# A change to a kernel

A Trainium2 kernel in raw Bass. Each change is traced through the code before it is run; then its result is given, and at the end why.

## The inputs

From the reference program:

~~~python
D_MODEL = 1024
BATCH = 1
SEQ = 2048
DEPTH = 1
DEC_BATCH = 1
DEC_SEQ = 512
PAST_LEN = 128
N_MIXERS = 4
D_FF = 4 * D_MODEL
EPS = 1e-6
POOL_WINDOWS = (2, 4, 8, 16)
N_POOL_GROUPS = len(POOL_WINDOWS)
POOL_GROUP = D_MODEL // N_POOL_GROUPS
CONV_WIDTH = 31
SGU_WIDTH = D_MODEL
SGU_HEADS = 4
SGU_HEAD_DIM = SGU_WIDTH // SGU_HEADS
SGU_CHUNK = 128
FNET_GROUPS = 4
FNET_GROUP = D_MODEL // FNET_GROUPS
N_POOL_LAYERS = (DEPTH - 0 + N_MIXERS - 1) // N_MIXERS
N_CONV_LAYERS = (DEPTH - 1 + N_MIXERS - 1) // N_MIXERS
N_SGU_LAYERS = (DEPTH - 2 + N_MIXERS - 1) // N_MIXERS
N_FNET_LAYERS = (DEPTH - 3 + N_MIXERS - 1) // N_MIXERS
kernel_name = "interleaved_pool_conv_sgu_fourier_encoder"
_drawn_inputs = setup_inputs
def setup_inputs(seed: int = 0) -> dict:
    key = jax.random.key(seed)
    ks = jax.random.split(key, 32)
    D = D_MODEL
    def nrm(k, shape, scale):
        return jax.random.normal(k, shape, jnp.float32) * scale
    def gain(k, shape):
        return 1.0 + 0.05 * jax.random.normal(k, shape, jnp.float32)
    return {
        "x_prompt": nrm(ks[0], (BATCH, SEQ, D), 1.0),
        "x_sample": nrm(ks[1], (DEC_BATCH, DEC_SEQ, D), 1.0),
        "norm_mix_g": gain(ks[2], (DEPTH, D)),
        "norm_mlp_g": gain(ks[3], (DEPTH, D)),
        "w_up": nrm(ks[4], (DEPTH, D, D_FF), D ** -0.5),
        "w_down": nrm(ks[5], (DEPTH, D_FF, D), D_FF ** -0.5),
        "final_norm_g": gain(ks[6], (D,)),
        "pool_w": nrm(ks[7], (N_POOL_LAYERS, N_POOL_GROUPS, POOL_GROUP, POOL_GROUP), POOL_GROUP ** -0.5),
        "pool_scale": gain(ks[8], (N_POOL_LAYERS, D)),
        "conv_w_in": nrm(ks[9], (N_CONV_LAYERS, D, 2 * D), D ** -0.5),
        "conv_b_in": nrm(ks[10], (N_CONV_LAYERS, 2 * D), 0.02),
        "conv_dw": nrm(ks[11], (N_CONV_LAYERS, CONV_WIDTH, D), CONV_WIDTH ** -0.5),
        "conv_dw_b": nrm(ks[12], (N_CONV_LAYERS, D), 0.02),
        "conv_ln_g": gain(ks[13], (N_CONV_LAYERS, D)),
        "conv_ln_b": nrm(ks[14], (N_CONV_LAYERS, D), 0.02),
        "conv_w_out": nrm(ks[15], (N_CONV_LAYERS, D, D), D ** -0.5),
        "conv_b_out": nrm(ks[16], (N_CONV_LAYERS, D), 0.02),
        "sgu_w_in": nrm(ks[17], (N_SGU_LAYERS, D, 2 * SGU_WIDTH), D ** -0.5),
        "sgu_b_in": nrm(ks[18], (N_SGU_LAYERS, 2 * SGU_WIDTH), 0.02),
        "sgu_ln_g": gain(ks[19], (N_SGU_LAYERS, SGU_WIDTH)),
        "sgu_ln_b": nrm(ks[20], (N_SGU_LAYERS, SGU_WIDTH), 0.02),
        "sgu_ws": nrm(ks[21], (N_SGU_LAYERS, SGU_HEADS, SGU_CHUNK, SGU_CHUNK), SGU_CHUNK ** -0.5),
        "sgu_bs": gain(ks[22], (N_SGU_LAYERS, SGU_HEADS, SGU_CHUNK)),
        "sgu_w_out": nrm(ks[23], (N_SGU_LAYERS, SGU_WIDTH, D), SGU_WIDTH ** -0.5),
        "sgu_b_out": nrm(ks[24], (N_SGU_LAYERS, D), 0.02),
        "fnet_w_out": nrm(ks[25], (N_FNET_LAYERS, D, D), D ** -0.5),
        "fnet_b_out": nrm(ks[26], (N_FNET_LAYERS, D), 0.02),
    }
def setup_inputs(seed=0):
    import zlib
    import numpy as np
    out = dict(_drawn_inputs(seed))
    spreads = {}
    factors = {}
    for name, (base, spread) in spreads.items():
        noise = np.random.default_rng([zlib.crc32(name.encode()), seed]).standard_normal(out[name].shape)
        drawn = base * np.exp(spread * noise) if base else spread * noise
        out[name] = __import__('jax').numpy.asarray(drawn.astype(out[name].dtype))
    for name, factor in factors.items():
        out[name] = (out[name] * factor).astype(out[name].dtype)
    return out
~~~

## The kernel

This version passes the check below. Parts that the changes do not touch are left out, as marked.

~~~python
from contextlib import ExitStack
import concourse.bass as bass
from concourse import mybir
from concourse.alu_op_type import AluOpType as ALU
P = 128
D = 1024
F = 4096
GT = 512
GROUPS = 5
EPS = 1e-6
WINDOWS = 4
WC = D // WINDOWS
CT = WC // P
HALO = 8
HT = GT + 2 * HALO
NORMS = GT // P + 1
DT = D // P
TT = GT // P
HALF = 512
NH = D // HALF
RING = 4
TURNS = CT + 1
FP = 4
PAIRS = F // (FP * P)
STEPS = GROUPS * PAIRS
UPS = STEPS * FP
FT = 2
P1, P5, P6, P3, P4, P7, P2 = range(7)
NP = 7
PRODUCTS = STEPS * NP
M_AT = {P5: 0, P6: 1, P1: 2, P2: 3, P3: 4, P4: 5, P7: 6}
A_SLOTS = 2
W_SLOTS = 3
W_MORE = 2
CACHED = PAIRS * NP
INNER = P - 2 * HALO
CUTS = [P - HALO + i * INNER for i in range(TT)]
OUT_AT = [0] + CUTS
OUT_N = [b - a for a, b in zip(OUT_AT, CUTS + [GT])]
ROW_AT = [0] + [c - HALO for c in CUTS]
ROW_N = [min(P, GT + HALO - at) for at in ROW_AT]
TILES = len(OUT_AT)
BAND = OUT_N[0]
TILE_ORDER = (0, 1, 4, 2, 3)
ACT_TILES = (0, 1, 4)
DVE_TILES = (2, 3)
LAST = GROUPS - 1
SLOTS = D // WC
WARM_UP = (20, 18)
FIRST = 0
FIRST_OUTS = WINDOWS * TT
STATS_STEP = 2
WINDOW_STEP = 3
MIXED_STEP = 7
SUM_STEPS = [sum(v + 2 for v in range(w)) for w in range(WINDOWS + 1)]
def end_order(g):
    return (0, 1, 2, 3) if g == LAST else (2, 3, 0, 1)
def is_boundary(n):
    return n > 0 and n % PAIRS == 0
def ring_turns():
    turns, at = {}, 0
    for n in range(STEPS + 1):
        for k in range(NP if n > 0 else 0):
            turns[NP * (n - 1) + k] = at
            at += 1
            if k == P7 and n < STEPS and pooled_window(n) is not None:
                for half in range(2):
                    turns[(*pooled_window(n), half)] = at
                    at += 1
    return turns
def pooled_window(n):
    g, w = n // PAIRS, n % PAIRS - WINDOW_STEP
    return (g + 1, w) if g < LAST and 0 <= w < WINDOWS else None
TURN = ring_turns()
def weight_slot(q):
    return q % W_SLOTS if q < CACHED else (3, 4, 2, 0, 1)[(q - CACHED) % (W_SLOTS + W_MORE)]
def slot_before(q):
    if q < CACHED:
        return q - W_SLOTS if q >= W_SLOTS else None
    return q - W_SLOTS - W_MORE if q >= CACHED + W_MORE else None
def build(nc, x, halos, w_up, w_down, pool_w, pool_scale, g_mix, g_mlp, g_fin, ends, bands, ident_in,
# ... lines 82 to 84 left out
    ACT = mybir.ActivationFunctionType
    pool_w_v = pool_w.rearrange("g (t p) e -> p (g t) e", p=P)
    ctx = ExitStack()
    with ctx:
        def sb(name, shape, dt=f32):
            return ctx.enter_context(nc.sbuf_tensor(name, shape, dt))
        def pb(name, shape):
            return ctx.enter_context(nc.psum_tensor(name, shape, f32))
        def sem(name):
            return ctx.enter_context(nc.semaphore(name))
        with ExitStack() as rooms:
            def room(name, shape, dt=f32):
                return rooms.enter_context(nc.sbuf_tensor(name, shape, dt))
# ... lines 98 to 103 left out
        with ExitStack() as rooms:
            pw_hi = rooms.enter_context(nc.sbuf_tensor("pw_hi", [P, WINDOWS * CT, WC], f32r))
            pw_lo = rooms.enter_context(nc.sbuf_tensor("pw_lo", [P, WINDOWS * CT, WC], f32r))
        with ExitStack() as rooms:
            w_more = rooms.enter_context(nc.sbuf_tensor("w_more", [P, W_MORE, 2, 2, HALF], f32r))
        wd_raw = sb("wd_raw", [P, FP, D])
        with ExitStack() as rooms:
            x1n = rooms.enter_context(nc.sbuf_tensor("x1n", [P, TT, D], f32))
        sums = [sb(f"sums{i}", [P, CT, HT]) for i in range(2)]
        dt_hi = sb("dt_hi", [P, CT, GT], f32r)
        dt_lo = sb("dt_lo", [P, CT, GT], f32r)
# ... lines 115 to 127 left out
        with ExitStack() as rooms:
            t_sum = rooms.enter_context(nc.sbuf_tensor("t_sum", [P, 2, HALF], f32))
# ... lines 130 to 134 left out
        eps = sb("eps", [P, NORMS])
# ... lines 136 to 142 left out
        me_m = sb("me_m", [P, TT])
        rs_m = sb("rs_m", [P, TT])
        ms_f = sb("ms_f", [P, TT])
        me_f = sb("me_f", [P, TT])
        rs_f = sb("rs_f", [P, TT])
        junk = dt_hi[:, :, :].rearrange("p c t -> p (c t)")
        m_flat = m_acc[:, :, :, :].rearrange("p k j e -> p (k j e)")
# ... lines 150 to 160 left out
        def first_out_bank(w, j):
            if w == 0:
                return (mix_ps if j < 2 else up_ps)[:, j % 2, :]
            return ring_ps[:, j, :]
        def h2_bank(m, d):
            if m is FIRST and d % 6 > 1:
                return ring_ps[:, d % 6 - 2, :]
            return mix_ps[:, d % (6 if m is FIRST else 2), :]
        def a_quad(n, r, k):
            return a_raw[:, n % 2, 2 * k:2 * k + 2, r * GT // 2:(r + 1) * GT // 2]
        def b_quad(k, h):
            return wd_raw[:, 2 * k:2 * k + 2, h * HALF:(h + 1) * HALF]
        def x_quad(r, h):
            return xr[:, 2 * r:2 * r + 2, h * HALF:(h + 1) * HALF]
        def product_sum(k):
            return m_acc[:, M_AT[k], :, :]
        def out_rows(j):
            r, i = j // 2, j % 2
            return m_acc[:, 3 + 2 * r:5 + 2 * r, i, :]
        def a_source(q):
            return {P5: s_sum[:, :, :], P6: s_sum[:, :, :], P3: s_sum[:, :, :], P7: s_sum[:, :, :],
                    P1: a_quad(q // NP, 0, 0), P4: a_quad(q // NP, 1, 1), P2: a_quad(q // NP, 0, 1)}[q % NP]
        def w_source(q):
            return {P5: t_sum[:, :, :], P6: t_sum[:, :, :], P4: t_sum[:, :, :],
                    P1: b_quad(0, 0), P3: b_quad(1, 1), P7: b_quad(0, 1), P2: b_quad(1, 0)}[q % NP]
        S_PLACE = {P5: 1, P6: 2, P3: 3, P7: 4}
        def w_operand(q):
            i = weight_slot(q)
            return w_slot[:, i, :, :, :] if i < W_SLOTS else w_more[:, i - W_SLOTS, :, :, :]
        def ring_pair(r):
            return ring_ps[:, 2 * (r % 2):2 * (r % 2) + 2, :]
# ... lines 192 to 216 left out
        ring_full = sem("ring_full")
        ring_read = sem("ring_read")
        combined = sem("combined")
        p4_begun = sem("p4_begun")
        first_full = sem("first_full")
        first_read = sem("first_read")
        xr_in = [sem(f"xr_in{j}") for j in range(TT)]
# ... lines 224 to 257 left out
        ms_f_done = sem("ms_f_done")
        me_f_done = sem("me_f_done")
        rs_f_done = sem("rs_f_done")
        final_done = sem("final_done")
        block = ctx.enter_context(nc.Block())
        def loads_of_slot(q):
            return sum(1 for p in range(CACHED, q + 1) if weight_slot(p) == weight_slot(q))
        def stores_of_slot(q):
            return sum(1 for p in range(min(q, CACHED)) if weight_slot(p) == weight_slot(q))
        def window_sums(engine, eng, w, ht, room, done_sem, done):
            src = ht
            for level in range(w + 1):
                shift = 2 ** level
                last = level == w
                first = HALO - 2 ** w
                n = GT + 2 ** (w + 1) - 2 * shift
                dst, to = room[level % 2], (2 ** w if last else 0)
                engine.tensor_tensor(dst[:, :, first + to:first + to + n], src[:, :, first:first + n],
                                     src[:, :, first + shift:first + shift + n], ALU.add).then_inc(done_sem, 1)
                done = done + 1
                eng.wait_ge(done_sem, done)
                src = dst
            ends_of = src[:, :, HALO:HALO + GT].rearrange("p c (a b) -> p c a b", b=HALO)
            both = ends_of[:, :, 0:GT // HALO:GT // HALO - 1, :]
            engine.tensor_tensor(both, both, end_scale[:, w, :, :, :], ALU.mult).then_inc(done_sem, 1)
        @block.sync
        def _(sp):
            def load_raw(n, k):
                if n > 0:
                    sp.wait_ge(w_lo_done, NP * (n - 1) + (P7 if k == 0 else P2) + 1)
                sp.dma_start(wd_raw[:, 2 * k:2 * k + 2, :], w_down[2 * n + k]).then_inc(raw_in[k], 16)
# ... lines 289 to 307 left out
            def load_rows(m):
                for j in range(TT):
                    sp.dma_start(xr[:, j, :], x[m, j * P:(j + 1) * P, :]).then_inc(xr_in[j], 16)
# ... lines 311 to 318 left out
            def load_pool_w(m, w):
                before = (m, w - 1) if w > 0 else (m - 1, WINDOWS - 1)
                if (*before, 1) in TURN:
                    sp.wait_ge(ring_full, TURN[(*before, 1)] + 1)
                sp.dma_start(pw_slot[:, :, :, :].rearrange("p s c e -> p (s c e)").bitcast(f32),
                             pw_cache[w]).then_inc(pw_slot_in, 16)
            def store(g):
                for i, j in enumerate(end_order(g)):
                    sp.wait_ge(final_done, TT * g + i + 1)
                    sp.dma_start(out[g, j * P:(j + 1) * P, :].rearrange("p (h e) -> p h e", h=NH),
                                 out_rows(j)).then_inc(out_moved, 16)
            x_rows = x.rearrange("g t d -> (g t) d")
            sp.dma_start(ident[:, :], ident_in).then_inc(ident_loaded, 16)
# ... lines 332 to 352 left out
            def step(n):
                q0 = NP * (n - 1)
                g, s = n // PAIRS, n % PAIRS
                mixes = g < LAST
                if mixes and s == STATS_STEP:
                    sp.wait_ge(ring_read, TURN[NP * PAIRS * g + P2] + 1)
                    sp.wait_ge(p4_begun, g + 1)
                    load_rows(g + 1)
                    load_halos(g + 1)
                    load_ends(g + 1)
                    load_pool_w(g + 1, 0)
                store_w(q0 + 3)
                load_w(q0 + 5)
                store_w(q0 + 4)
                load_w(q0 + 6)
                store_w(q0 + 5)
                load_w(q0 + 7)
                if 0 < n < PAIRS:
                    load_raw(n, 0)
                store_w(q0 + 6)
                load_w(q0 + 8)
                if 0 < n < PAIRS:
                    load_raw(n, 1)
                store_w(q0 + 7)
                load_w(q0 + 9)
                store_w(q0 + 8)
                load_w(q0 + 10)
                if mixes and WINDOW_STEP <= s < WINDOW_STEP + WINDOWS - 1:
                    load_pool_w(g + 1, s - WINDOW_STEP + 1)
                if is_boundary(n):
                    if n == PAIRS:
                        sp.wait_ge(w_lo_done, CACHED)
                        sp.dma_start(g_fin_b[:, :, :].rearrange("p h e -> p (h e)"),
                                     g_fin.partition_broadcast(P)).then_inc(g_fin_in, 16)
                    store(n // PAIRS - 1)
                store_w(q0 + 9)
                load_w(q0 + 11)
# ... lines 390 to 393 left out
        def _(act):
# ... lines 395 to 401 left out
            def split_wu(u):
                if u >= UPS:
                    return
                act.wait_ge(wu_in[u % FT], 16 * (u // FT + 1))
                if u >= FT:
                    act.wait_ge(up_done, u - FT + 1)
                nc.scalar.copy(wu_hi[:, u % FT, :, :], wu_raw[:, u % FT, :, :]).then_inc(wu_hi_done, 1)
                load_wu(u + 1)
            def split_w(q):
                if not 0 <= q < CACHED:
                    return
                n, k = q // NP, q % NP
                if k in (P5, P6, P4):
                    act.wait_ge(t_done, 4 * n + {P5: 1, P6: 3, P4: 4}[k])
                elif k == P7:
                    act.wait_ge(t_done, 4 * n + 2)
                else:
                    act.wait_ge(raw_in[0 if k == P1 else 1], 16 * (n + 1))
                if q >= W_SLOTS:
                    act.wait_ge(ring_full, TURN[slot_before(q)] + 1)
                    act.wait_ge(w_stored[weight_slot(q)], 16 * stores_of_slot(q))
                nc.scalar.copy(w_operand(q)[:, 0, :, :], w_source(q)).then_inc(w_hi_done, 1)
            def split_a(q):
                if not 0 <= q < PRODUCTS:
                    return
                n, k = q // NP, q % NP
                if k in S_PLACE:
                    act.wait_ge(s_done, 4 * n + S_PLACE[k])
                act.wait_ge(sq_done, FP * n + (2 if k == P1 else FP))
                if q >= A_SLOTS:
                    act.wait_ge(ring_full, TURN[q - A_SLOTS] + 1)
                nc.scalar.copy(a_slot[:, q % A_SLOTS, 0, :, :], a_source(q)).then_inc(a_hi_done, 1)
            def activate(u):
                n, f = u // FP, u % FP
                a = a_raw[:, n % 2, f, :]
                act.wait_ge(up_done, u + 1)
                if n >= 2:
                    act.wait_ge(a_lo_done, NP * (n - 1))
                nc.scalar.activation(a, up_ps[:, u % FT, :], ACT.Relu).then_inc(relu_done, 1)
                act.wait_ge(relu_done, u + 1)
                nc.scalar.activation(a, a, ACT.Square).then_inc(sq_done, 1)
            def mean_square(src, dst, rows=P, squares=junk):
                return nc.scalar.activation(squares[0:rows, :], src, ACT.Square, scale=D ** -0.5, accum_out=dst)
# ... lines 445 to 471 left out
            def split_pooled(m, w):
                act.wait_ge(diff_done, WINDOWS * (m - 1) + w + 1)
                nc.scalar.copy(dt_hi[:, :, :], sums[w % 2][:, :, HALO:HALO + GT]).then_inc(dt_hi_done, 1)
            def mixed_stats(m):
                act.wait_ge(ring_read, TURN[(m, WINDOWS - 1, 1)] + 1)
                for j in range(TT):
                    if j > 0:
                        act.wait_ge(ms_m_done, TT * (m - 1) + j)
                    mean_square(xr[:, j, :], ms_m[:, j:j + 1]).then_inc(ms_m_done, 1)
            def norm_mixed(m):
                act.wait_ge(rs_m_done, m)
                for j in range(TT):
                    nc.scalar.activation(x1n[:, j, :], xr[:, j, :], ACT.Copy,
                                         scale=rs_m[:, j:j + 1]).then_inc(x1n_done, 1)
            def split_h2(m, d):
                act.wait_ge(transposed, DT * m + d + 1)
                nc.scalar.activation(h2_hi[:, d, :], h2_bank(m, d), ACT.Copy,
                                     scale=g_mlp_c[:, d:d + 1]).then_inc(h2_hi_done, 1)
            def final_stats(g, r):
                squares = dt_hi[:, :, :]
                if r == 0:
                    act.wait_ge(combined, NP * g + 4)
                    act.wait_ge(ring_read, TURN[NP * (PAIRS * (g + 1) - 1) + P2] + 1)
                else:
                    act.wait_ge(combined, NP * (g + 1))
                for j in (2 * r, 2 * r + 1):
                    i = end_order(g).index(j)
                    if i > 0:
                        act.wait_ge(ms_f_done, TT * g + i)
                    nc.scalar.activation(squares, out_rows(j), ACT.Square, scale=D ** -0.5,
                                         accum_out=ms_f[:, j:j + 1]).then_inc(ms_f_done, 1)
            act.wait_ge(const_set, 3)
            mean_square(eps[:, 0:1], warm[:, :], squares=warm_square)
            for i in ACT_TILES:
# ... lines 506 to 554 left out
            def step(n):
                q0 = NP * (n - 1)
                g, s = n // PAIRS, n % PAIRS
                mixes, w = g < LAST, s - WINDOW_STEP
                windows = mixes and 0 <= w < WINDOWS
                if windows:
                    keep_turned(g + 1, w)
                activate(4 * n)
                split_wu(4 * n + 2)
                split_a(q0 + 2)
                split_w(q0 + 3)
                split_a(q0 + 3)
                split_w(q0 + 4)
                if windows:
                    keep_turned_halos(g + 1, w)
                if mixes and s == MIXED_STEP:
                    mixed_stats(g + 1)
                activate(4 * n + 1)
                split_wu(4 * n + 3)
                split_a(q0 + 4)
                split_w(q0 + 5)
                split_a(q0 + 5)
                split_w(q0 + 6)
                if mixes and s == STATS_STEP:
                    row_stats(g + 1)
                if windows:
                    split_pooled(g + 1, w)
                if mixes and s == MIXED_STEP:
                    norm_mixed(g + 1)
                activate(4 * n + 2)
                split_wu(4 * n + 4)
                split_a(q0 + 6)
                split_w(q0 + 7)
                split_a(q0 + 7)
                split_w(q0 + 8)
                if mixes and 0 <= s - STATS_STEP < WINDOWS:
                    norm_rows(g + 1, s - STATS_STEP)
                activate(4 * n + 3)
                split_wu(4 * n + 5)
                split_a(q0 + 8)
                split_w(q0 + 9)
            def boundary(n):
# ... lines 597 to 604 left out
                split_h2(g, 4)
                split_h2(g, 5)
                split_a(q0 + P3)
                split_w(q0 + P4)
                split_a(q0 + P4)
                split_h2(g, 6)
                split_h2(g, 7)
                split_w(q0 + P7)
                split_a(q0 + P7)
                split_w(q0 + P2)
                activate(4 * n)
                split_wu(4 * n + 2)
# ... lines 617 to 631 left out
                    step(n)
            for k in range(2, NP):
                split_a(NP * (STEPS - 1) + k)
            final_stats(LAST, 0)
            final_stats(LAST, 1)
        @block.vector
        def _(dve):
            def split_wu(u):
                if u >= UPS:
                    return
                dve.wait_ge(wu_hi_done, u + 1)
                nc.vector.tensor_tensor(wu_lo[:, u % FT, :, :], wu_raw[:, u % FT, :, :],
                                        wu_hi[:, u % FT, :, :].bitcast(f32), ALU.subtract).then_inc(wu_lo_done, 1)
            def split_w(q):
                if not 0 <= q < CACHED:
                    return
                hi, lo = (w_operand(q)[:, s, :, :] for s in range(2))
                dve.wait_ge(w_hi_done, q + 1)
                nc.vector.tensor_tensor(lo, w_source(q), hi.bitcast(f32), ALU.subtract).then_inc(w_lo_done, 1)
            def split_a(q):
                if not 0 <= q < PRODUCTS:
                    return
                i = q % A_SLOTS
                dve.wait_ge(a_hi_done, q + 1)
                nc.vector.tensor_tensor(a_slot[:, i, 1, :, :], a_source(q), a_slot[:, i, 0, :, :].bitcast(f32),
                                        ALU.subtract).then_inc(a_lo_done, 1)
            def sum_w(n, k):
                if n >= PAIRS:
                    return
                t = t_sum[:, :, :]
                if k == P5:
                    dve.wait_ge(raw_in[0], 16 * (n + 1))
                    if n > 0:
                        dve.wait_ge(w_lo_done, NP * (n - 1) + P4 + 1)
                    nc.vector.tensor_tensor(t, b_quad(0, 1), b_quad(0, 0), ALU.subtract).then_inc(t_done, 1)
                elif k == P7:
                    dve.wait_ge(raw_in[1], 16 * (n + 1))
                    dve.wait_ge(t_done, 4 * n + 1)
                    nc.vector.tensor_tensor(b_quad(0, 1), b_quad(1, 1), b_quad(0, 1), ALU.subtract).then_inc(t_done, 1)
                elif k == P6:
                    dve.wait_ge(w_lo_done, NP * n + P5 + 1)
                    dve.wait_ge(t_done, 4 * n + 2)
                    nc.vector.tensor_tensor(t, b_quad(1, 1), t, ALU.subtract).then_inc(t_done, 1)
                elif k == P4:
                    dve.wait_ge(w_lo_done, NP * n + P6 + 1)
                    dve.wait_ge(t_done, 4 * n + 3)
                    nc.vector.tensor_tensor(t, t, b_quad(1, 0), ALU.subtract).then_inc(t_done, 1)
            def sum_a(n, k):
                if not 0 <= n < STEPS:
                    return
                s = s_sum[:, :, :]
                before = {P5: NP * (n - 1) + P7, P6: NP * n + P5, P3: NP * n + P6, P7: NP * n + P3}[k]
                if before >= 0:
                    dve.wait_ge(a_lo_done, before + 1)
                if k == P5:
                    dve.wait_ge(sq_done, FP * (n + 1))
                    nc.vector.tensor_tensor(s, a_quad(n, 1, 0), a_quad(n, 1, 1), ALU.add).then_inc(s_done, 1)
                elif k == P6:
                    dve.wait_ge(s_done, 4 * n + 1)
                    nc.vector.tensor_tensor(s, s, a_quad(n, 0, 0), ALU.subtract).then_inc(s_done, 1)
                elif k == P3:
                    dve.wait_ge(s_done, 4 * n + 2)
                    nc.vector.tensor_tensor(s, a_quad(n, 0, 1), s, ALU.subtract).then_inc(s_done, 1)
                elif k == P7:
                    nc.vector.tensor_tensor(s, a_quad(n, 0, 0), a_quad(n, 1, 0), ALU.subtract).then_inc(s_done, 1)
            def evict(q):
                n, k = q // NP, q % NP
                g, s = n // PAIRS, n % PAIRS
                r = TURN[q]
                dst, src = product_sum(k), ring_pair(r)
                if s == 0 and g > 0 and k == P3:
                    dve.wait_ge(out_moved, 16 * TT * g)
                if s == PAIRS - 1 and k in (P7, P2):
                    dve.wait_ge(combined, NP * g + {P2: 1, P7: 5}[k])
                dve.wait_ge(ring_full, r + 1)
                if s == 1 and k == P4:
                    dve.wait_ge(p4_begun, g + 1)
                if s > 0:
                    nc.vector.tensor_tensor(dst, src, dst, ALU.add).then_inc(ring_read, 1)
                elif k in (P5, P6, P1):
                    nc.vector.tensor_copy(dst, src).then_inc(ring_read, 1)
                elif k == P4:
                    nc.vector.tensor_tensor(dst, src, x_quad(1, 0), ALU.subtract).then_inc(ring_read, 1)
                    dve.wait_ge(ring_read, r + 1)
                    nc.vector.tensor_tensor(dst, dst, x_quad(1, 1), ALU.add).then_inc(p4_begun, 1)
                else:
                    rest = {P3: x_quad(0, 1), P7: x_quad(1, 1), P2: x_quad(0, 0)}[k]
                    nc.vector.tensor_tensor(dst, src, rest, ALU.add).then_inc(ring_read, 1)
            def combine(g, i):
                q0 = NP * (PAIRS * (g + 1) - 1)
                p1, p2, p3, p4, p5, p6, p7 = (product_sum(k) for k in (P1, P2, P3, P4, P5, P6, P7))
                if i == 1:
                    dve.wait_ge(ring_read, TURN[q0 + P1] + 1)
                    nc.vector.tensor_tensor(p2, p2, p1, ALU.add).then_inc(combined, 1)
                elif i == 2:
                    dve.wait_ge(ring_read, TURN[q0 + P6] + 1)
                    nc.vector.tensor_tensor(p6, p6, p1, ALU.add).then_inc(combined, 1)
                elif i == 3:
                    dve.wait_ge(ring_read, TURN[q0 + P3] + 1)
                    nc.vector.tensor_tensor(p3, p3, p5, ALU.add).then_inc(combined, 1)
                elif i == 4:
                    dve.wait_ge(combined, NP * g + 3)
                    nc.vector.tensor_tensor(p3, p3, p6, ALU.add).then_inc(combined, 1)
                elif i == 5:
                    dve.wait_ge(combined, NP * g + 2)
                    nc.vector.tensor_tensor(p7, p7, p6, ALU.add).then_inc(combined, 1)
                elif i == 6:
                    dve.wait_ge(ring_read, TURN[q0 + P7] + 1)
                    nc.vector.tensor_tensor(p4, p7, p4, ALU.subtract).then_inc(combined, 1)
                elif i == 7:
                    dve.wait_ge(combined, NP * g + 6)
                    nc.vector.tensor_tensor(p7, p7, p5, ALU.add).then_inc(combined, 1)
            def add_pooled(m, w):
                c = slice(w * WC, (w + 1) * WC)
                for half in range(2):
                    r = TURN[(m, w, half)]
                    rows = xr[:, 2 * half:2 * half + 2, c]
                    dve.wait_ge(ring_full, r + 1)
                    nc.vector.tensor_tensor(rows, ring_pair(r)[:, :, 0:WC], rows, ALU.add).then_inc(ring_read, 1)
            def first_add_pooled(w):
                c = slice(w * WC, (w + 1) * WC)
                for j in range(TT):
                    dve.wait_ge(first_full, TT * w + j + 1)
                    nc.vector.tensor_tensor(xr[:, j, c], first_out_bank(w, j)[:, 0:WC], xr[:, j, c],
                                            ALU.add).then_inc(first_read, 1)
            def subtract_own(m, w):
                dve.wait_ge(summed, SUM_STEPS[WINDOWS] * (m - 1) + SUM_STEPS[w + 1])
                s = sums[w % 2][:, :, HALO:HALO + GT]
                nc.vector.scalar_tensor_tensor(s, s, 0.5 ** (w + 1), ht[:, :, HALO:HALO + GT],
                                               ALU.mult, ALU.subtract).then_inc(diff_done, 1)
            def split_pooled(m, w):
                dve.wait_ge(dt_hi_done, WINDOWS * (m - 1) + w + 1)
                nc.vector.tensor_tensor(dt_lo[:, :, :], sums[w % 2][:, :, HALO:HALO + GT],
                                        dt_hi[:, :, :].bitcast(f32), ALU.subtract).then_inc(dt_lo_done, 1)
            def split_h2(m, d):
                dve.wait_ge(h2_hi_done, DT * m + d + 1)
                nc.vector.scalar_tensor_tensor(h2_lo[:, d, :], h2_bank(m, d), g_mlp_c[:, d:d + 1],
                                               h2_hi[:, d, :].bitcast(f32),
                                               ALU.mult, ALU.subtract).then_inc(h2_lo_done, 1)
            def finish(g):
                dve.wait_ge(g_fin_in, 16)
                for i, j in enumerate(end_order(g)):
                    dve.wait_ge(rs_f_done, TT * g + i + 1)
                    nc.vector.scalar_tensor_tensor(out_rows(j), out_rows(j), rs_f[:, j:j + 1], g_fin_b[:, :, :],
                                                   ALU.mult, ALU.mult).then_inc(final_done, 1)
            nc.vector.memset(power[:, :], -0.5).then_inc(const_set, 1)
            nc.vector.memset(eps[:, :], EPS).then_inc(const_set, 1)
            nc.vector.memset(ms_x[:, :], 1.0).then_inc(const_set, 1)
            dve.wait_ge(const_set, 3)
            def scale_band(i):
                dve.wait_ge(band_in[min(i, 1)], 16)
                dve.wait_ge(first_rs_done, TILE_ORDER.index(i) + 1)
                nc.vector.tensor_scalar(band_x[:, i, :, 0:OUT_N[i]], band[:, min(i, 1), :, 0:OUT_N[i]],
                                        rs_x[:, i:i + 1], None, ALU.mult).then_inc(band_scaled[i], 1)
            scale_band(0)
            scale_band(1)
# ... lines 788 to 828 left out
            def step(n):
                q0 = NP * (n - 1)
                g, s = n // PAIRS, n % PAIRS
                w = s - WINDOW_STEP
                windows = g < LAST and 0 <= w < WINDOWS
                split_wu(4 * n + 2)
                if n > 0:
                    evict(q0 + P1)
                    split_a(q0 + P6)
                    sum_a(n - 1, P3)
                    split_w(q0 + P3)
                    evict(q0 + P5)
                    split_a(q0 + P3)
                    sum_a(n - 1, P7)
                    split_w(q0 + P4)
                split_wu(4 * n + 3)
                if n > 0:
                    evict(q0 + P6)
                    split_a(q0 + P4)
                    split_w(q0 + P7)
                    evict(q0 + P3)
                    split_a(q0 + P7)
                    split_w(q0 + P2)
                if windows:
                    subtract_own(g + 1, w)
                    split_pooled(g + 1, w)
                split_wu(4 * n + 4)
                if n > 0:
                    evict(q0 + P4)
                    split_a(q0 + P2)
                    evict(q0 + P7)
                sum_w(n, P5)
                split_w(q0 + NP + P1)
                split_a(q0 + NP + P1)
                if windows:
                    add_pooled(g + 1, w)
                split_w(q0 + NP + P5)
                sum_w(n, P7)
                sum_w(n, P6)
                split_wu(4 * n + 5)
                sum_a(n, P5)
                if n > 0:
                    evict(q0 + P2)
                split_a(q0 + NP + P5)
                if not is_boundary(n + 1):
                    sum_a(n, P6)
                    split_w(q0 + NP + P6)
                    sum_w(n, P4)
            def boundary(n):
# ... lines 878 to 891 left out
                split_h2(g, 4)
                split_h2(g, 5)
                split_a(q0 + P3)
                evict(q0 + P6)
                split_w(q0 + P4)
                split_h2(g, 6)
                split_h2(g, 7)
                sum_a(n - 1, P7)
                split_a(q0 + P4)
                split_w(q0 + P7)
                evict(q0 + P3)
                split_a(q0 + P7)
                split_w(q0 + P2)
                for i in range(1, 5):
                    combine(g - 1, i)
                split_wu(4 * n + 2)
                evict(q0 + P4)
                split_a(q0 + P2)
                combine(g - 1, 5)
                evict(q0 + P7)
                split_wu(4 * n + 3)
                split_a(q0 + NP + P1)
                combine(g - 1, 6)
                combine(g - 1, 7)
                evict(q0 + P2)
                split_wu(4 * n + 4)
# ... lines 918 to 929 left out
            evict(q0 + P1)
            split_a(q0 + P6)
            sum_a(STEPS - 1, P3)
            combine(LAST, 1)
            evict(q0 + P5)
            split_a(q0 + P3)
            sum_a(STEPS - 1, P7)
            evict(q0 + P6)
            split_a(q0 + P4)
            combine(LAST, 2)
            evict(q0 + P3)
            split_a(q0 + P7)
            combine(LAST, 3)
            split_a(q0 + P2)
            combine(LAST, 4)
            evict(q0 + P4)
            combine(LAST, 5)
            evict(q0 + P7)
            evict(q0 + P2)
            combine(LAST, 6)
            combine(LAST, 7)
            finish(LAST)
        @block.gpsimd
        def _(pool):
            def rms(ms, me, rs, width, me_sem, count, rs_sem, add=None):
                nc.gpsimd.tensor_tensor(me, ms, eps[:, 0:width] if add is None else add, ALU.add).then_inc(me_sem, 1)
                pool.wait_ge(me_sem, count)
                nc.gpsimd.tensor_tensor(rs, me, power[:, 0:width], ALU.pow).then_inc(rs_sem, 1)
            def row_rms(m):
                pool.wait_ge(ms_x_done, NORMS * m)
                rms(ms_x[:, :], me_x[:, :], rs_x[:, :], NORMS, me_x_done, m, rs_x_done)
            def mixed_rms(m):
                pool.wait_ge(ms_m_done, TT * m)
                rms(ms_m[:, :], me_m[:, :], rs_m[:, :], TT, me_m_done, WINDOWS + 1 + m, rs_m_done)
            def final_rms(g):
                for i, j in enumerate(end_order(g)):
                    c = slice(j, j + 1)
                    pool.wait_ge(ms_f_done, TT * g + i + 1)
                    rms(ms_f[:, c], me_f[:, c], rs_f[:, c], 1, me_f_done, TT * g + i + 1, rs_f_done)
            def next_sums(m, w):
                pool.wait_ge(ends_in, 16 * m)
                pool.wait_ge(ht_done, TURNS * (WINDOWS * (m - 1) + w + 1))
                window_sums(nc.gpsimd, pool, w, ht, sums, summed,
                            SUM_STEPS[WINDOWS] * (m - 1) + SUM_STEPS[w])
            pool.wait_ge(const_set, 3)
            for k, i in enumerate(TILE_ORDER):
                c = slice(i, i + 1)
                pool.wait_ge(first_ms_done[i], 1)
                rms(ms_x[:, c], me_x[:, c], rs_x[:, c], 1, first_me_done, k + 1, first_rs_done)
            for w in range(WINDOWS):
                part = slice(w * CT, (w + 1) * CT)
                pool.wait_ge(pool_hi, w + 1)
                nc.gpsimd.tensor_tensor(pw_lo[:, part, :], pw_raw[:, part, :], pw_hi[:, part, :].bitcast(f32),
                                        ALU.subtract).then_inc(pool_lo, 1)
            def split_first_wu(u):
                pool.wait_ge(wu_hi_done, u + 1)
                nc.gpsimd.tensor_tensor(wu_lo[:, u, :, :], wu_raw[:, u, :, :], wu_hi[:, u, :, :].bitcast(f32),
                                        ALU.subtract).then_inc(wu_lo_done, 1)
            split_first_wu(0)
            for i in range(WINDOWS - 1):
                pool.wait_ge(ms_part_done, TT * (i + 1))
                if i > 0:
                    pool.wait_ge(me_m_done, i)
                nc.gpsimd.tensor_tensor(me_m[:, :], ms_part[:, i, :], me_m[:, :] if i > 0 else eps[:, 0:TT],
                                        ALU.add).then_inc(me_m_done, 1)
            pool.wait_ge(me_m_done, WINDOWS - 1)
            for h in range(2):
                c = slice(h * TT // 2, (h + 1) * TT // 2)
                pool.wait_ge(ms_part_done, TT * (WINDOWS - 1) + (h + 1) * TT // 2)
                rms(ms_part[:, WINDOWS - 1, c], me_m[:, c], rs_m[:, c], TT // 2, me_m_done, WINDOWS + h,
                    first_rs_m_done, me_m[:, c])
            split_first_wu(1)
            for n in range(STEPS):
                g, s = n // PAIRS, n % PAIRS
                if is_boundary(n):
                    final_rms(g - 1)
                if g < LAST and s == STATS_STEP:
                    row_rms(g + 1)
                if g < LAST and 0 <= s - WINDOW_STEP < WINDOWS:
                    next_sums(g + 1, s - WINDOW_STEP)
                if g < LAST and s == MIXED_STEP:
                    mixed_rms(g + 1)
            final_rms(LAST)
        @block.tensor
        def _(pe):
            def up_tile(u, each=lambda d: None):
                pe.wait_ge(wu_lo_done, u + 1)
                if u >= FT:
# ... lines 1018 to 1089 left out
            def keep_clock(count):
                for _ in range(count):
                    nc.tensor.transpose(ring_ps[:, 3, 0:P], ident[:, :], ident[:, :])
# ... lines 1093 to 1116 left out
            def first_transpose(d):
                pe.wait_ge(first_x1n[d // (DT // NH)], TT)
                transpose(FIRST, d)
# ... lines 1120 to 1127 left out
            def step(n):
                q0 = NP * (n - 1)
                g, w = n // PAIRS, n % PAIRS - WINDOW_STEP
                windows = g < LAST and 0 <= w < WINDOWS
                if windows:
                    turn_window(g + 1, w)
                up_tile(4 * n)
                product(q0 + 0)
                product(q0 + 1)
                if windows:
                    turn_halos(g + 1, w)
                up_tile(4 * n + 1)
                product(q0 + 2)
                product(q0 + 3)
                up_tile(4 * n + 2)
                product(q0 + 4)
                product(q0 + 5)
                if windows:
                    pool_out(g + 1, w)
                up_tile(4 * n + 3)
                product(q0 + 6)
# ... lines 1149 to 1173 left out
    scale = np.ones((GROUPS, WINDOWS, 2, HALO), np.float32)
# ... lines 1175 to 1181 left out
    scale = np.broadcast_to(scale[:, None, :, None], (GROUPS, P, WINDOWS, CT, 2, HALO))
# ... lines 1183 to 1195 left out
def kernel(x_prompt, x_sample, norm_mix_g, norm_mlp_g, w_up, w_down, final_norm_g, pool_w, pool_scale, **unused):
# ... lines 1197 to 1221 left out
    args = [nc.dram_tensor(name, a.shape, mybir.dt.float32, kind="ExternalInput").ap() for name, a in arrays.items()]
    out = nc.dram_tensor("out", (GROUPS, GT, D), mybir.dt.float32, kind="ExternalOutput").ap()
    w_cache = nc.dram_tensor("w_cache", (CACHED, P, 4 * HALF), mybir.dt.float32, kind="Internal").ap()
    pw_cache = nc.dram_tensor("pw_cache", (WINDOWS, P, 2, CT * WC), mybir.dt.float32, kind="Internal").ap()
# ... lines 1226 to 1231 left out
~~~

## The check

Each version is built for the chip and then run in the instruction-level simulator with its race detector on. The run must end, and the outputs must be finite and agree with the reference within bounds. A version can fail by a data race, a semaphore race, a deadlock, NaN or inf, wrong values, a read of memory that it has not written, or a refusal by the build. The simulator fills memory that was never written with NaN and refuses most reads of bytes that still belong to an earlier tile. The race detector takes semaphore waits and drains, with what follows from them, as order. Queue order serves between TensorE's matmuls and transposes, except in the row-tile case below; on another engine it does not order a compute instruction's write after an earlier compute instruction's read, whatever the distance. It also counts as data races, when nothing orders them, two engines on one PSUM bank and 32-partition quadrant, reads included; two matmuls from different row tiles of one tiling mode into one bank and quadrant; and two Pool instructions in which different Q7 cores both read or both write the same 16 partitions, the cores being counted from each operand's start partition. A wait on an engine's compute instruction covers its earlier compute instructions. Most reads of SBUF or PSUM bytes last written under another tensor's name are refused, padding included.

## Change 1, to the kernel above

~~~diff
--- before.py
+++ after.py
@@ -25,7 +25,7 @@
 STEPS = GROUPS * PAIRS
 UPS = STEPS * FP
 FT = 2
-P1, P5, P6, P3, P4, P7, P2 = range(7)
+P1, P5, P6, P3, P7, P4, P2 = range(7)
 NP = 7
 PRODUCTS = STEPS * NP
 M_AT = {P5: 0, P6: 1, P1: 2, P2: 3, P3: 4, P4: 5, P7: 6}
@@ -49,12 +49,13 @@
 WARM_UP = (20, 18)
 FIRST = 0
 FIRST_OUTS = WINDOWS * TT
+END_ORDER = (2, 3, 0, 1)
+POOL_SUMS = (1, 3, 2, 5)
+DVE_SUMS = (4, 6, 7)
 STATS_STEP = 2
 WINDOW_STEP = 3
 MIXED_STEP = 7
 SUM_STEPS = [sum(v + 2 for v in range(w)) for w in range(WINDOWS + 1)]
-def end_order(g):
-    return (0, 1, 2, 3) if g == LAST else (2, 3, 0, 1)
 def is_boundary(n):
     return n > 0 and n % PAIRS == 0
 def ring_turns():
@@ -63,7 +64,7 @@
         for k in range(NP if n > 0 else 0):
             turns[NP * (n - 1) + k] = at
             at += 1
-            if k == P7 and n < STEPS and pooled_window(n) is not None:
+            if k == P4 and n < STEPS and pooled_window(n) is not None:
                 for half in range(2):
                     turns[(*pooled_window(n), half)] = at
                     at += 1
@@ -143,6 +144,8 @@
         me_m = sb("me_m", [P, TT])
         rs_m = sb("rs_m", [P, TT])
         ms_f = sb("ms_f", [P, TT])
+        ms_end = sb("ms_end", [P, 2])
+        me_end = sb("me_end", [P, 2])
         me_f = sb("me_f", [P, TT])
         rs_f = sb("rs_f", [P, TT])
         junk = dt_hi[:, :, :].rearrange("p c t -> p (c t)")
@@ -217,6 +220,9 @@
         ring_full = sem("ring_full")
         ring_read = sem("ring_read")
         combined = sem("combined")
+        pool_combined = sem("pool_combined")
+        ms_end_done = sem("ms_end_done")
+        me_end_done = sem("me_end_done")
         p4_begun = sem("p4_begun")
         first_full = sem("first_full")
         first_read = sem("first_read")
@@ -264,6 +270,13 @@
             return sum(1 for p in range(CACHED, q + 1) if weight_slot(p) == weight_slot(q))
         def stores_of_slot(q):
             return sum(1 for p in range(min(q, CACHED)) if weight_slot(p) == weight_slot(q))
+        def wait_combined(eng, g, i):
+            if g < LAST:
+                eng.wait_ge(combined, NP * g + i)
+            elif i in POOL_SUMS:
+                eng.wait_ge(pool_combined, POOL_SUMS.index(i) + 1)
+            else:
+                eng.wait_ge(combined, NP * g + DVE_SUMS.index(i) + 1)
         def window_sums(engine, eng, w, ht, room, done_sem, done):
             src = ht
             for level in range(w + 1):
@@ -323,7 +336,7 @@
                 sp.dma_start(pw_slot[:, :, :, :].rearrange("p s c e -> p (s c e)").bitcast(f32),
                              pw_cache[w]).then_inc(pw_slot_in, 16)
             def store(g):
-                for i, j in enumerate(end_order(g)):
+                for i, j in enumerate(END_ORDER):
                     sp.wait_ge(final_done, TT * g + i + 1)
                     sp.dma_start(out[g, j * P:(j + 1) * P, :].rearrange("p (h e) -> p h e", h=NH),
                                  out_rows(j)).then_inc(out_moved, 16)
@@ -488,18 +501,27 @@
                 nc.scalar.activation(h2_hi[:, d, :], h2_bank(m, d), ACT.Copy,
                                      scale=g_mlp_c[:, d:d + 1]).then_inc(h2_hi_done, 1)
             def final_stats(g, r):
-                squares = dt_hi[:, :, :]
+                q0 = NP * (PAIRS * (g + 1) - 1)
                 if r == 0:
-                    act.wait_ge(combined, NP * g + 4)
-                    act.wait_ge(ring_read, TURN[NP * (PAIRS * (g + 1) - 1) + P2] + 1)
+                    wait_combined(act, g, 4)
+                    act.wait_ge(ring_read, TURN[q0 + P2] + 1)
                 else:
-                    act.wait_ge(combined, NP * (g + 1))
+                    wait_combined(act, g, 7)
+                    act.wait_ge(ring_read, TURN[q0 + P4] + 1)
                 for j in (2 * r, 2 * r + 1):
-                    i = end_order(g).index(j)
+                    i = END_ORDER.index(j)
                     if i > 0:
                         act.wait_ge(ms_f_done, TT * g + i)
-                    nc.scalar.activation(squares, out_rows(j), ACT.Square, scale=D ** -0.5,
-                                         accum_out=ms_f[:, j:j + 1]).then_inc(ms_f_done, 1)
+                    halves = 1 if g == LAST and r == 0 else NH
+                    nc.scalar.activation(dt_hi[:, 0:halves, :], out_rows(j)[:, 0:halves, :], ACT.Square,
+                                         scale=D ** -0.5, accum_out=ms_f[:, j:j + 1]).then_inc(ms_f_done, 1)
+            def last_stats():
+                wait_combined(act, LAST, 4)
+                for j in range(2):
+                    if j > 0:
+                        act.wait_ge(ms_end_done, j)
+                    nc.scalar.activation(dt_lo[:, 0:1, :], out_rows(j)[:, 1:2, :], ACT.Square,
+                                         scale=D ** -0.5, accum_out=ms_end[:, j:j + 1]).then_inc(ms_end_done, 1)
             act.wait_ge(const_set, 3)
             mean_square(eps[:, 0:1], warm[:, :], squares=warm_square)
             for i in ACT_TILES:
@@ -605,12 +627,12 @@
                 split_h2(g, 4)
                 split_h2(g, 5)
                 split_a(q0 + P3)
+                split_w(q0 + P7)
+                split_a(q0 + P7)
+                split_h2(g, 6)
+                split_h2(g, 7)
                 split_w(q0 + P4)
                 split_a(q0 + P4)
-                split_h2(g, 6)
-                split_h2(g, 7)
-                split_w(q0 + P7)
-                split_a(q0 + P7)
                 split_w(q0 + P2)
                 activate(4 * n)
                 split_wu(4 * n + 2)
@@ -632,8 +654,9 @@
                     step(n)
             for k in range(2, NP):
                 split_a(NP * (STEPS - 1) + k)
+            last_stats()
+            final_stats(LAST, 1)
             final_stats(LAST, 0)
-            final_stats(LAST, 1)
         @block.vector
         def _(dve):
             def split_wu(u):
@@ -701,12 +724,16 @@
                 dst, src = product_sum(k), ring_pair(r)
                 if s == 0 and g > 0 and k == P3:
                     dve.wait_ge(out_moved, 16 * TT * g)
-                if s == PAIRS - 1 and k in (P7, P2):
-                    dve.wait_ge(combined, NP * g + {P2: 1, P7: 5}[k])
+                if s == PAIRS - 1 and k in (P7, P4, P2):
+                    wait_combined(dve, g, {P7: 5, P4: 6, P2: 1}[k])
+                if q == PRODUCTS - NP + P3:
+                    wait_combined(dve, g, 3)
                 dve.wait_ge(ring_full, r + 1)
                 if s == 1 and k == P4:
                     dve.wait_ge(p4_begun, g + 1)
-                if s > 0:
+                if s == PAIRS - 1 and k == P4:
+                    nc.vector.tensor_tensor(dst, dst, src, ALU.subtract).then_inc(ring_read, 1)
+                elif s > 0:
                     nc.vector.tensor_tensor(dst, src, dst, ALU.add).then_inc(ring_read, 1)
                 elif k in (P5, P6, P1):
                     nc.vector.tensor_copy(dst, src).then_inc(ring_read, 1)
@@ -730,7 +757,9 @@
                     dve.wait_ge(ring_read, TURN[q0 + P3] + 1)
                     nc.vector.tensor_tensor(p3, p3, p5, ALU.add).then_inc(combined, 1)
                 elif i == 4:
-                    dve.wait_ge(combined, NP * g + 3)
+                    dve.wait_ge(ring_read, TURN[q0 + P3] + 1)
+                    wait_combined(dve, g, 2)
+                    wait_combined(dve, g, 3)
                     nc.vector.tensor_tensor(p3, p3, p6, ALU.add).then_inc(combined, 1)
                 elif i == 5:
                     dve.wait_ge(combined, NP * g + 2)
@@ -739,7 +768,7 @@
                     dve.wait_ge(ring_read, TURN[q0 + P7] + 1)
                     nc.vector.tensor_tensor(p4, p7, p4, ALU.subtract).then_inc(combined, 1)
                 elif i == 7:
-                    dve.wait_ge(combined, NP * g + 6)
+                    wait_combined(dve, g, 6)
                     nc.vector.tensor_tensor(p7, p7, p5, ALU.add).then_inc(combined, 1)
             def add_pooled(m, w):
                 c = slice(w * WC, (w + 1) * WC)
@@ -770,7 +799,7 @@
                                                ALU.mult, ALU.subtract).then_inc(h2_lo_done, 1)
             def finish(g):
                 dve.wait_ge(g_fin_in, 16)
-                for i, j in enumerate(end_order(g)):
+                for i, j in enumerate(END_ORDER):
                     dve.wait_ge(rs_f_done, TT * g + i + 1)
                     nc.vector.scalar_tensor_tensor(out_rows(j), out_rows(j), rs_f[:, j:j + 1], g_fin_b[:, :, :],
                                                    ALU.mult, ALU.mult).then_inc(final_done, 1)
@@ -840,23 +869,23 @@
                     evict(q0 + P5)
                     split_a(q0 + P3)
                     sum_a(n - 1, P7)
-                    split_w(q0 + P4)
+                    split_w(q0 + P7)
                 split_wu(4 * n + 3)
                 if n > 0:
                     evict(q0 + P6)
+                    split_a(q0 + P7)
+                    split_w(q0 + P4)
+                    evict(q0 + P3)
                     split_a(q0 + P4)
-                    split_w(q0 + P7)
-                    evict(q0 + P3)
-                    split_a(q0 + P7)
                     split_w(q0 + P2)
                 if windows:
                     subtract_own(g + 1, w)
                     split_pooled(g + 1, w)
                 split_wu(4 * n + 4)
                 if n > 0:
+                    evict(q0 + P7)
+                    split_a(q0 + P2)
                     evict(q0 + P4)
-                    split_a(q0 + P2)
-                    evict(q0 + P7)
                 sum_w(n, P5)
                 split_w(q0 + NP + P1)
                 split_a(q0 + NP + P1)
@@ -892,26 +921,26 @@
                 split_h2(g, 4)
                 split_h2(g, 5)
                 split_a(q0 + P3)
+                sum_a(n - 1, P7)
                 evict(q0 + P6)
-                split_w(q0 + P4)
+                split_w(q0 + P7)
                 split_h2(g, 6)
                 split_h2(g, 7)
-                sum_a(n - 1, P7)
+                split_a(q0 + P7)
+                split_w(q0 + P4)
+                evict(q0 + P3)
                 split_a(q0 + P4)
-                split_w(q0 + P7)
-                evict(q0 + P3)
-                split_a(q0 + P7)
                 split_w(q0 + P2)
                 for i in range(1, 5):
                     combine(g - 1, i)
                 split_wu(4 * n + 2)
-                evict(q0 + P4)
-                split_a(q0 + P2)
                 combine(g - 1, 5)
                 evict(q0 + P7)
+                split_a(q0 + P2)
+                combine(g - 1, 6)
+                evict(q0 + P4)
                 split_wu(4 * n + 3)
                 split_a(q0 + NP + P1)
-                combine(g - 1, 6)
                 combine(g - 1, 7)
                 evict(q0 + P2)
                 split_wu(4 * n + 4)
@@ -930,24 +959,20 @@
             evict(q0 + P1)
             split_a(q0 + P6)
             sum_a(STEPS - 1, P3)
-            combine(LAST, 1)
             evict(q0 + P5)
             split_a(q0 + P3)
             sum_a(STEPS - 1, P7)
             evict(q0 + P6)
+            split_a(q0 + P7)
+            evict(q0 + P3)
             split_a(q0 + P4)
-            combine(LAST, 2)
-            evict(q0 + P3)
-            split_a(q0 + P7)
-            combine(LAST, 3)
+            combine(LAST, 4)
+            evict(q0 + P7)
             split_a(q0 + P2)
-            combine(LAST, 4)
+            combine(LAST, 6)
             evict(q0 + P4)
-            combine(LAST, 5)
-            evict(q0 + P7)
+            combine(LAST, 7)
             evict(q0 + P2)
-            combine(LAST, 6)
-            combine(LAST, 7)
             finish(LAST)
         @block.gpsimd
         def _(pool):
@@ -962,10 +987,26 @@
                 pool.wait_ge(ms_m_done, TT * m)
                 rms(ms_m[:, :], me_m[:, :], rs_m[:, :], TT, me_m_done, WINDOWS + 1 + m, rs_m_done)
             def final_rms(g):
-                for i, j in enumerate(end_order(g)):
+                for i, j in enumerate(END_ORDER):
                     c = slice(j, j + 1)
                     pool.wait_ge(ms_f_done, TT * g + i + 1)
-                    rms(ms_f[:, c], me_f[:, c], rs_f[:, c], 1, me_f_done, TT * g + i + 1, rs_f_done)
+                    halves = g == LAST and j < 2
+                    rms(ms_f[:, c], me_f[:, c], rs_f[:, c], 1, me_f_done, TT * g + i + 1, rs_f_done,
+                        me_end[:, c] if halves else None)
+            def last_sums():
+                q0 = NP * (STEPS - 1)
+                p1, p2, p3, p5, p6, p7 = (product_sum(k) for k in (P1, P2, P3, P5, P6, P7))
+                pool.wait_ge(ring_read, TURN[q0 + P1] + 1)
+                nc.gpsimd.tensor_tensor(p2, p2, p1, ALU.add).then_inc(pool_combined, 1)
+                pool.wait_ge(ring_read, TURN[q0 + P5] + 1)
+                nc.gpsimd.tensor_tensor(p3, p3, p5, ALU.add).then_inc(pool_combined, 1)
+                pool.wait_ge(ring_read, TURN[q0 + P6] + 1)
+                nc.gpsimd.tensor_tensor(p6, p6, p1, ALU.add).then_inc(pool_combined, 1)
+                wait_combined(pool, LAST, 2)
+                nc.gpsimd.tensor_tensor(p7, p7, p6, ALU.add).then_inc(pool_combined, 1)
+                pool.wait_ge(ms_end_done, 2)
+                nc.gpsimd.tensor_tensor(me_end[:, :], ms_end[:, :], eps[:, 0:2], ALU.add).then_inc(me_end_done, 1)
+                pool.wait_ge(me_end_done, 1)
             def next_sums(m, w):
                 pool.wait_ge(ends_in, 16 * m)
                 pool.wait_ge(ht_done, TURNS * (WINDOWS * (m - 1) + w + 1))
@@ -1009,6 +1050,7 @@
                     next_sums(g + 1, s - WINDOW_STEP)
                 if g < LAST and s == MIXED_STEP:
                     mixed_rms(g + 1)
+            last_sums()
             final_rms(LAST)
         @block.tensor
         def _(pe):
~~~

### Trace

1. Hunks in order.
   - Constants: P7 becomes 4 and P4 becomes 5.
   - `END_ORDER`, `POOL_SUMS` and `DVE_SUMS` are added, and `end_order` goes.
   - `ring_turns` puts window turns after `k == P4`.
   - `ms_end` and `me_end` [128, 2] and three semaphores are added.
   - `wait_combined` is added.
   - `store`, `finish`, `final_stats` and `final_rms` use `END_ORDER`. Group 4 also splits the sum of squares for rows 0 and 1.
   - ACT's `boundary` and tail are reordered, and `last_stats` is added.
   - `evict` gains waits, and a subtract for P4 at s = 7. `combine` 4 and 7 change waits.
   - DVE's `step`, `boundary` and tail are reordered.
   - Pool gains `last_sums`.

2. Does renumbering break the index order of the splits? ACT's `step` is numeric, so it is unchanged by index. DVE's `step` now gives w3, evict 1, a3, w4 (P7), evict 2, a4, w5 (P4), evict 3, a5, w6, evict 4, a6, evict 5. By index that equals the old list, so `w_hi_done, q + 1` and `a_hi_done, q + 1` count in order. ACT's `boundary` gives a3, w4, a4, h6, h7, w5, a5, w6, also unchanged by index. The printed part of PE's `step` uses plain numbers. PE's boundary, `product`, `store_w` and `load_w` are left out and are not guessed at.

3. Is `s_sum` ready for P7 one place earlier? ACT waits `s_done, 4n + 4`. DVE issues `sum_a(n-1, P7)` straight after `split_a(q0 + P3)`, waiting on `a_lo_done` = 7(n-1)+4. In `boundary` it was moved before `evict(q0 + P6)`, so it precedes `split_a(q0 + P7)`. The next P5 sum waits for 7(n-1)+5, which is P7's low split and the last reader of `s_sum`. Nothing overtakes it.

4. Are `t_sum` and `wd_raw` safe? Sums run P5, P7, P6, P4. ACT's w4 waits `t_done` 4n+2 and w5 waits 4n+4. For n = 1, the P5 sum waits `w_lo_done` = 0+5+1 = 6, which includes P4's split. `load_raw(1, 0)` now waits for 5, covering P1 and P7 (the readers of k = 0). The P5 and P7 sums precede P7's split, while the later P6 and P4 sums read only `b_quad(1, *)` and `t`. `load_raw(1, 1)` waits for 7, after P2. The early release is covered.

5. Ring turns: with windows, turns run index 0 to 5, two pooled, then index 6. DVE runs `evict(q0 + P4)` (index 5), `add_pooled`, then `evict(q0 + P2)`. PE runs product 5, `pool_out`, product 6. Parity and the `ring_read` counts agree.

6. Is the new P4 arithmetic right? Over s = 0..6 the buffer holds the partial p4. Combine 5 adds p6 into p7, evict P7 waits for it and completes p7, and combine 6 waits for P7's `ring_read` and writes p7 − p4. Evict P4 waits for combine 6 and computes `dst - src`, which is p7 − the whole p4. Combine 7 then changes p7, after waiting for combine 6, which read it. For g = 0 the waits are 5, 6 and 6 on `combined`, and the seven combines are issued in numeric order. Sign and order hold. The subtract takes one PSUM input, which the Trainium skill allows VectorE.

7. Group 4 moves sums 1, 3, 2, 5 to Pool. `pool_combined` reaches 1, 2, 3, 4; `combined` stands at 28 from four groups and rises to 29, 30, 31 for sums 4, 6, 7. Each target:
   - p2 += p1 waits for `ring_read` of P1; evict P2 waits for 1.
   - p3 += p5 waits for P5. Step 38's P3 eviction is earlier. `q == PRODUCTS - NP + P3` is q = 276, and that eviction waits for 2.
   - p6 += p1 waits for P6.
   - p7 += p6 waits for 3; evict P7 waits for 4.
   - Combine 4 waits for P3's eviction and for pool counts 3 and 2.

   Could combine 4 collide with Pool's fourth sum? Both only read p6. Combine 7 and Pool both only read p5. All operands are SBUF and start at partition 0, so Q7 cores keep their own partitions, and the one read of an earlier Pool output (p6) waits on its semaphore. `combined` has only DVE increments and `pool_combined` only Pool ones, so neither count is ambiguous.

8. Does the tail deadlock? DVE runs evict 0, a2, sum P3, evict 1, a3, sum P7, evict 2, a4, evict 3, a5, combine 4, evict 4, a6, combine 6, evict 5, combine 7, evict 6. ACT's a6 needs ring 4 full, which needs only a4 and earlier evictions. Pool's four sums need evictions 0, 1, 2, and eviction 3 needs pool count 2. ACT then waits in `last_stats` for 29, and only afterwards does Pool's `ms_end_done, 2` matter; no DVE work before `finish` waits on that. No cycle.

9. Statistics: `out_rows(0..1)` take m_acc 3 (P2) and 4 (P3). `last_stats` squares half 1, P3, which is final after combine 4. `final_stats(LAST, 0)` squares half 0, P2, after its eviction. `me_end` is `ms_end` + eps; `rms` adds `me_end[:, c]` in place of eps, so eps counts once. Order is 2, 3, 0, 1 in ACT, Pool, DVE and SP: `ms_f_done` 17, 18 for rows 2 and 3, then 19, 20. Rows 2 and 3 wait for 31 and P4's `ring_read`. For earlier groups the calls sit in left-out lines, but their order already was 2, 3, 0, 1.

10. Is `dt_lo` free as scratch? PE's last reads are in `pool_out(4, 3)`, and ACT has since waited on later `ring_full` counts. Its bytes may overlap the closed `x1n` room, but the last norm, transposes and splits come no later than the start of group 4. The two writes are separated by `ms_end_done, 1`. `dt_hi` writes in the last group chain by `ms_f_done`. `ms_end` is written by `accum_out` before Pool reads it, and `me_end` is waited for by `me_end_done, 1`.

11. Does `finish` overwrite rows still being read? The P3 halves of rows 0 and 1 are read by `last_stats`, whose `ms_end_done` Pool takes before `rs_f_done`; the other halves go through `ms_f_done`. Evict P3 of a new group, index 3, is still the first to write an output row, and it keeps `out_moved, 16 * TT * g`. The two new tensors add 8 bytes of payload each per partition, and the SBUF total cannot be formed.

12. Weighing: no fault was found in the printed lines. The riskiest new access is Pool's `p3 += p5` beside DVE's eviction into p3, closed by `if q == PRODUCTS - NP + P3: wait_combined(dve, g, 3)`. What remains open is the left-out boundary code, chiefly PE's. The forecast is a pass.

Verdict before the run: it passes the check (chance of passing: 88 in 100).

### Result

The version passed the check. It also gave the right result on a Trainium2 chip.

## Why change 1 passed

A near version deadlocked:

~~~text
DeadlockException: Deadlock detected!
simulate(): machine quiescent with 26 timeline(s) still parked — deadlock:
  core 0 I-1929: parked on SemWait { wait: SyncWait { sync_type: semaphore, id: 130, ant_name: Some("s_done"), wait_mode: sem_ge_imm, wait_value: Some(32), wait_reg: None }, receive_overhead_ns: 4 }
  core 0 I-230: parked on SemWait { wait: SyncWait { sync_type: semaphore, id: 118, ant_name: Some("w_lo_done"), wait_mode: sem_ge_imm, wait_value: Some(55), wait_reg: None }, receive_overhead_ns: 0 }
[cut]
~~~

From that version to this one:

~~~diff
--- before.py
+++ after.py
@@ -922,9 +922,9 @@
                 split_h2(g, 5)
                 split_a(q0 + P3)
+                sum_a(n - 1, P7)
                 evict(q0 + P6)
                 split_w(q0 + P7)
                 split_h2(g, 6)
                 split_h2(g, 7)
-                sum_a(n - 1, P7)
                 split_a(q0 + P7)
                 split_w(q0 + P4)
~~~

The place that could most easily have broken is `boundary`, where ACT and DVE wait on each other. After the renumbering ACT runs `split_a(q0 + P7)` before `split_h2(g, 6)` and `split_h2(g, 7)`. Through `S_PLACE` that split waits for `s_done` at 4(n − 1) + 4, n being the boundary's step, which DVE's `sum_a(n - 1, P7)` supplies. DVE's own `split_h2` waits on `h2_hi_done`, which ACT's `split_h2` increments. The sum must therefore stand ahead of DVE's `split_h2(g, 6)`; this version puts it straight after `split_a(q0 + P3)`.

The near version had it after `split_h2(g, 7)`: ACT waited for the sum, DVE for ACT. At the first boundary n − 1 = 7, so the wait is 4·7 + 4 = 32, the message's `s_done` value. `w_lo_done` 55 is DVE's split of 49 + `P4` = 54, which comes later in its queue; that wait is likely downstream, as its owner is not named. The message shows the waits; the cycle follows from the code.

In the kernel before the change, ACT's split before `split_h2(g, 6)` was P4's, which has no `s_done` wait; P7's came after both, so the late sum was harmless. The chip result was right too.

The rule comes from the code: each engine runs its list in order, so a producer must not queue behind work that needs its consumer.

The trace in hindsight. The forecast was right. Step 3 came nearest: it noted that `sum_a(n-1, P7)` was moved before `evict(q0 + P6)`. Its reason, "so it precedes `split_a(q0 + P7)`", is true but holds in the deadlocking version too; the order against `split_h2(g, 6)` is what matters. Step 2 listed ACT's a4, h6, h7 without setting them against DVE's list, and step 8 searched for a cycle in the tail only.

Step 10 rests partly on left-out `pool_out`, and step 12 leaves the boundary open, although the deciding ACT and DVE lines are printed. The pass settles, for the simulator, the doubts about PE's left-out boundary and the scratch use of `dt_lo`.

To carry over. When work is renumbered across in-order engines, put the two engines' lists side by side and check that each sum a consumer waits for is issued before the producer's engine waits on anything queued behind that consumer.
